# A change to a kernel

A Trainium2 kernel in raw Bass. Each change is traced through the code before it is run; then its result is given, and at the end why.

## The inputs

From the reference program:

~~~python
D_MODEL = 1024
BATCH = 1
SEQ = 256
DEPTH = 2
HEAD_DIM = 64
CONV_CH = D_MODEL // 4
FOX_HEADS = (D_MODEL // 4) // HEAD_DIM
DIL_HEADS = (D_MODEL // 2) // HEAD_DIM
FOX_W = FOX_HEADS * HEAD_DIM
DIL_W = DIL_HEADS * HEAD_DIM
CONV_K = 31
DIL_CONFIGS = ((128, 1), (512, 4), (2048, 16))
BLK = 128
ROPE_THETA = 10000.0
D_FF = 2816
ALPHA = (2 * DEPTH) ** 0.25
BETA = (8 * DEPTH) ** -0.25
LN_EPS = 1e-5
FORGET_BIAS_CENTER = 3.0
IN_WIDTHS = (CONV_CH, CONV_CH, FOX_W, FOX_W, FOX_W, FOX_HEADS, DIL_W, DIL_W, DIL_W)
IN_COLS = sum(IN_WIDTHS)
SPLIT_POINTS = tuple(int(v) for v in np.cumsum(IN_WIDTHS)[:-1])
kernel_name = "hymba_style_conv_fox_dilated_deepnorm"
_drawn_inputs = setup_inputs
def setup_inputs(seed: int = 0) -> dict:
    key = jax.random.key(seed)
    ks = jax.random.split(key, 12)
    f32 = jnp.float32
    x = jax.random.normal(ks[0], (BATCH, SEQ, D_MODEL), f32)
    w_in = jax.random.normal(ks[1], (DEPTH, D_MODEL, IN_COLS), f32) * D_MODEL ** -0.5
    w_o = jax.random.normal(ks[2], (DEPTH, D_MODEL, D_MODEL), f32) * (D_MODEL ** -0.5) * BETA
    forget_bias = FORGET_BIAS_CENTER + 0.5 * jax.random.normal(ks[3], (DEPTH, FOX_HEADS), f32)
    conv_w = jax.random.normal(ks[4], (DEPTH, CONV_K, CONV_CH), f32) * CONV_K ** -0.5
    conv_b = 0.02 * jax.random.normal(ks[5], (DEPTH, CONV_CH), f32)
    conv_ln_g = 1.0 + 0.02 * jax.random.normal(ks[6], (DEPTH, CONV_CH), f32)
    conv_ln_b = 0.02 * jax.random.normal(ks[7], (DEPTH, CONV_CH), f32)
    ffn_w_in = jax.random.normal(ks[8], (DEPTH, 2, D_MODEL, 2 * D_FF), f32) * D_MODEL ** -0.5
    ffn_w_out = jax.random.normal(ks[9], (DEPTH, 2, D_FF, D_MODEL), f32) * (D_FF ** -0.5) * BETA
    ln_g = 1.0 + 0.02 * jax.random.normal(ks[10], (DEPTH, 3, D_MODEL), f32)
    ln_b = 0.02 * jax.random.normal(ks[11], (DEPTH, 3, D_MODEL), f32)
    return {"x": x, "w_in": w_in, "w_o": w_o, "forget_bias": forget_bias,
            "conv_w": conv_w, "conv_b": conv_b, "conv_ln_g": conv_ln_g,
            "conv_ln_b": conv_ln_b, "ffn_w_in": ffn_w_in, "ffn_w_out": ffn_w_out,
            "ln_g": ln_g, "ln_b": ln_b}
def setup_inputs(seed=0):
    import zlib
    import numpy as np
    out = dict(_drawn_inputs(seed))
    spreads = {}
    factors = {'conv_b': 8.0, 'conv_ln_g': 22.221, 'conv_ln_b': 22.446, 'forget_bias': 26.488}
    for name, (base, spread) in spreads.items():
        noise = np.random.default_rng([zlib.crc32(name.encode()), seed]).standard_normal(out[name].shape)
        drawn = base * np.exp(spread * noise) if base else spread * noise
        out[name] = __import__('jax').numpy.asarray(drawn.astype(out[name].dtype))
    for name, factor in factors.items():
        out[name] = (out[name] * factor).astype(out[name].dtype)
    return out
~~~

## The kernel

This version passes the check below. Parts that the changes do not touch are left out, as marked.

~~~python
from contextlib import ExitStack
import numpy as np
import concourse.bass as bass
from concourse import mybir
F32 = mybir.dt.float32
F32R = mybir.dt.float32r
ALU = mybir.AluOpType
ACT = mybir.ActivationFunctionType
AX = mybir.AxisListType
P = 128
SEQ, D, DEPTH = 256, 1024, 2
T = SEQ // P
KT = D // P
BANK = 512
HALVES = D // BANK
HD = 64
CONV_CH, FOX_H, DIL_H, CONV_K = 256, 4, 8, 31
CB = CONV_CH // P
D_FF = 2816
CHUNK = 256
NCH = D_FF // CHUNK
ALPHA = (2 * DEPTH) ** 0.25
SCALE = (0.5, 1.0, 0.5)
EPS = 1e-5
MASKED = -(2.0 ** 100)
COL_CONV, COL_FQK, COL_FV = 0, 512, 1024
COL_CQ = COL_FV + FOX_H * HD + FOX_H
COL_CK, COL_CV = COL_CQ + DIL_H * HD, COL_CQ + 2 * DIL_H * HD
FVF = FOX_H * HD + FOX_H
FFN_UNITS = 3 * NCH
MIX_UNITS = 15
BASE = {0: 0, 1: FFN_UNITS, 2: FFN_UNITS + MIX_UNITS}
UNITS = 2 * FFN_UNITS + MIX_UNITS
RING = 3
UNIT = 4 * BANK
SLOT = KT * FVF
assert UNITS % RING == 0 and all(b % RING == 0 for b in BASE.values()) and SLOT >= UNIT
SLOTS = [("head", 0), ("head", 1), ("head", 2), ("head", 3), ("head", 4), ("head", 5), ("fq", 0), ("fk", 0),
         ("head", 6), ("head", 7), ("conv", 0), ("head", 8), ("head", 9), ("convy", 0), ("head", 10),
         ("head", 11)]
CONV_SLOT = SLOTS.index(("conv", 0))
STEPS = len(SLOTS) + 2
HEADS = DIL_H + FOX_H
FILL = {0: [(8, 0, 0), (8, 0, 1)], 1: [(8, 1, 0)], 2: [(8, 1, 1), (9, 0, 0)], 3: [(9, 0, 1)],
# ... lines 45 to 48 left out
TAIL = [(14, 0, 0), (14, 0, 1), (13, 1, 1), (14, 1, 0), (14, 1, 1)]
HI_AT = {1: 10, 3: 11, 6: 12, 10: 13, 12: 14, 15: 15}
FQK_AT = {4: 0, 5: 1}
FV_AT = {6: 0, 8: 1}
LF_STEP = 9
BEGIN_AT = {7: 0, 9: 1}
FREES_AT = {0: 7, 8: 10}
WO_KT = {11: (4, 5), 12: (6, 7), 13: (0, 1), 14: (2, 3)}
Y_KT = (4, 5, 6, 7, 2, 3)
RSTD_AT, RSTD_CONV = (0, 4, 6), 2
EARLY = P
CAUSAL = 3 * P
TAPS_AT = {}
# ... lines 62 to 80 left out
    def tri(m):
        return np.concatenate([m[0:P, 0:P], m[P:, :]], axis=1)
    le = (np.arange(P)[:, None] <= np.arange(P)[None, :]).astype(np.float32)
    after = tri((q > k).astype(np.float32))
# ... lines 85 to 87 left out
def trunk(nc, x, w_in, w_o, ffn_in, ffn_out, ln_gb, conv_wb, rows, consts, out):
    with ExitStack() as ctx:
        def sb(name, shape, dt=F32):
            return ctx.enter_context(nc.sbuf_tensor(name, shape, dt))
        def sem(name):
            return ctx.enter_context(nc.semaphore(name))
        raw = sb("raw", [P, RING, SLOT])
        w_hi = sb("w_hi", [P, RING, SLOT], F32R)
        w_lo = sb("w_lo", [P, RING, SLOT], F32R)
        xn = sb("xn", [P, T, D])
        xT_hi = sb("xT_hi", [P, KT, SEQ], F32R)
        xT_lo = sb("xT_lo", [P, KT, SEQ], F32R)
# ... lines 100 to 109 left out
        cst = sb("cst", [P, consts.shape[1]])
# ... lines 111 to 144 left out
        bank = [ctx.enter_context(nc.psum_tensor(f"bank{i}", [P, BANK], F32)) for i in range(4)]
        ybank = [ctx.enter_context(nc.psum_tensor(f"ybank{i}", [P, BANK], F32)) for i in range(4)]
# ... lines 147 to 157 left out
        def counted(name, n):
            s = sem(name)
            per[name] = n
            return s
        raw_loaded = [counted(f"raw_loaded{i}", 32 * UNITS // RING) for i in range(RING)]
        hi_done = counted("hi_done", UNITS)
        lo_done = counted("lo_done", UNITS)
        unit_used = counted("unit_used", UNITS)
        gu_done = counted("gu_done", 2 * NCH * T)
# ... lines 167 to 179 left out
        xn_ready = counted("xn_ready", 3 * T * HALVES)
        xT_psum = counted("xT_psum", 3 * T * HALVES)
        xT_hi_done = counted("xT_hi_done", 3 * T * HALVES)
        xT_ready = counted("xT_ready", 3 * T * HALVES)
# ... lines 184 to 208 left out
        yaT_hi_done = counted("yaT_hi_done", 1)
        yaT_ready = counted("yaT_ready", 1)
        s_done = counted("s_done", HEADS)
        mx_ready = counted("mx_ready", HEADS)
        exp_done = counted("exp_done", HEADS)
        rden_done = counted("rden_done", HEADS)
        p_ready = counted("p_ready", HEADS)
        pT_psum = counted("pT_psum", HEADS)
        pT_ready = counted("pT_ready", HEADS)
        pv_done = counted("pv_done", HEADS)
        y_hi_done = counted("y_hi_done", HEADS // 2)
        y_ready = counted("y_ready", HEADS // 2)
        x0_loaded = sem("x0_loaded")
        x1_loaded = sem("x1_loaded")
        cst_loaded = sem("cst_loaded")
        tables_loaded = sem("tables_loaded")
        setup_done = sem("setup_done")
        pool_setup = sem("pool_setup")
        loads_begun = sem("loads_begun")
        stored = sem("stored")
        def count(s, l, k):
            return l * per[s.name] + k
        def unit_count(l, u):
            return l * UNITS + u + 1
        def slot_load(l, u_static, c=0):
            return (l * (UNITS // RING) + u_static // RING + c + 1) * 32
        block = ctx.enter_context(nc.Block())
        @block.sync
        def _(eng):
            w_in_v = w_in.rearrange("l (k p) n -> l p k n", p=P)
            ffn_in_v = ffn_in.rearrange("l w (k p) (g n) -> (l w) g p k n", p=P, g=2)
            ffn_out_v = ffn_out.rearrange("l w (k p) n -> (l w) p k n", p=P)
            w_o_v = w_o.rearrange("l (k p) n -> l p k n", p=P)
            ln_gb_v = ln_gb.rearrange("l j n -> (l j) n")
            def wait_apart(semaphore, value):
                eng.wait_ge(semaphore, value)
                eng.sem_inc(loads_begun, 1)
            def wait_slot(l, u):
                wait_apart(lo_done, unit_count(l, u))
            def load_ffn_in(l, w, u_static, u, half, c):
                wait_slot(l, u)
                s = u_static % RING
                for g in range(2):
                    dst = raw[:, s, 0:UNIT].rearrange("p (k g n) -> p k g n", k=4, g=2)[:, :, g, :]
                    src = ffn_in_v[bass.ds(2 * l + w, 1), g, :, 4 * half:4 * half + 4, bass.ds(c * CHUNK, CHUNK)]
                    eng.dma_start(dst, src.rearrange("a p k n -> (a p) k n")).then_inc(raw_loaded[s], 16)
            def load_ffn_out(l, w, u_static, u, c):
                wait_slot(l, u)
                s = u_static % RING
                for j in range(2):
                    dst = raw[:, s, 0:UNIT].rearrange("p (k n) -> p k n", k=2)[:, j, :]
                    src = ffn_out_v[bass.ds(2 * l + w, 1), :, bass.ds(2 * c + j, 1), :]
                    eng.dma_start(dst, src.rearrange("a p k n -> (a p) (k n)")).then_inc(raw_loaded[s], 16)
            def load_gb(l, j):
                wait_apart(xn_ready, count(xn_ready, l, 4 * j + 4))
                eng.dma_start(gb[:, :, :].rearrange("p a n -> p (a n)"),
                              ln_gb_v[bass.ds(3 * l + j, 1), :].broadcast_to([P, 2 * D])).then_inc(gb_loaded, 16)
            def ffn(l, w):
                b = BASE[2 * w]
                load_ffn_in(l, w, b, b, 0, 0)
                load_ffn_in(l, w, b + 1, b + 1, 1, 0)
                with eng.Fori(1, NCH) as c:
                    load_ffn_in(l, w, b + 2, b + 3 * c - 1, 0, c)
                    load_ffn_in(l, w, b + 3, b + 3 * c, 1, c)
                    load_ffn_out(l, w, b + 4, b + 3 * c + 1, c - 1)
                load_gb(l, 2 * w)
                load_ffn_out(l, w, b + FFN_UNITS - 1, b + FFN_UNITS - 1, NCH - 1)
            def load_unit(l, u, view, source):
                wait_slot(l, BASE[1] + u)
                k = source.shape[1] // 2
                for j in range(2):
                    eng.dma_start(view[:, j * k:j * k + k, :], source[:, j * k:j * k + k, :])\
                       .then_inc(raw_loaded[u % RING], 16)
            def mixer(l):
                w_l = w_in_v[bass.ds(l, 1)].rearrange("a p k n -> (a p) k n")
                o_l = w_o_v[bass.ds(l, 1)].rearrange("a p k n -> (a p) k n")
                for g, col in enumerate((COL_CONV, COL_CQ, COL_CK, COL_CV, COL_FQK)):
                    for half in range(2):
                        u = 2 * g + half
                        view = raw[:, u % RING, 0:UNIT].rearrange("p (k n) -> p k n", k=4)
                        load_unit(l, u, view, w_l[:, 4 * half:4 * half + 4, col:col + BANK])
                    if g == 0:
                        eng.dma_start(small[:, :], rows[bass.ds(l, 1), 0, :].broadcast_to([P, rows.shape[2]]))\
                           .then_inc(small_loaded, 16)
                        eng.dma_start(cwb[:, :, :].rearrange("p c k -> p (c k)"),
                                      conv_wb[bass.ds(l, 1)].rearrange("a p n -> (a p) n")).then_inc(small_loaded, 16)
                load_gb(l, 1)
                view = raw[:, 10 % RING, :].rearrange("p (k n) -> p k n", k=KT)
                load_unit(l, 10, view, w_l[:, :, COL_FV:COL_FV + FVF])
                for u, (k0, _) in WO_KT.items():
                    view = raw[:, u % RING, 0:UNIT].rearrange("p (k n) -> p k n", k=2)
                    load_unit(l, u, view, o_l[:, k0:k0 + 2, :])
            eng.dma_start(xn[:, 0, :], x[0:P, :]).then_inc(x0_loaded, 16)
            eng.dma_start(cst[:, 0:EARLY], consts[:, 0:EARLY]).then_inc(cst_loaded, 16)
            for l in range(DEPTH):
                ffn(l, 0)
                mixer(l)
                ffn(l, 1)
            for t in range(T):
                eng.wait_ge(xn_ready, count(xn_ready, DEPTH, HALVES * (t + 1)))
                eng.dma_start(out[t * P:(t + 1) * P, :], xn[:, t, :]).then_inc(stored, 16)
            eng.wait_ge(stored, 16 * T)
        @block.tensor
        def _(eng):
            def wait_unit(l, u):
                eng.wait_ge(lo_done, unit_count(l, u) + RING)
            def frees(first, signal):
                if signal is not None:
                    first.then_inc(signal, 1)
            def transposes(dst, blocks, last_unit=None):
                for n, blk in enumerate(blocks):
                    m = eng.transpose(dst[:, n * P:(n + 1) * P], blk, ident)
                    if n == 0:
                        frees(m, last_unit)
                return m
            def stage_x(l, j, t):
                for h in range(HALVES):
                    if t > 0:
                        eng.wait_ge(xT_ready, count(xT_ready, l, 4 * j + h + 1))
                    eng.wait_ge(xn_ready, count(xn_ready, l, 4 * j + 2 * t + h + 1))
                    blocks = [xn[:, t, (4 * h + k) * P:(4 * h + k + 1) * P] for k in range(4)]
                    transposes(bank[2 + h], blocks, unit_used if t == h == 0 else None).then_inc(xT_psum, 1)
            def open_sums():
                eng.wait_ge(zeros_ready, 1)
                for y in ybank:
                    m = eng.matmul(y[:, :], ident, hid[:, :, :].rearrange("p t n -> p (t n)"), start=True, stop=True)
                m.then_inc(sum_open, 1)
            def project(dst, slot, half, t, width=BANK, kts=4, last_unit=None, parts=("hi", "lo"),
                        ks=None, onto=False):
                wh = w_hi[:, slot, 0:kts * width].rearrange("p (k n) -> p k n", k=kts)
# ... lines 339 to 352 left out
                return m
            def first_unit(l, j, t, dst):
                n = 4 * j + 2 * t + 1
                eng.wait_ge(xT_hi_done, count(xT_hi_done, l, n))
                project(dst, 0, 0, t, parts=("hi",))
                eng.wait_ge(xT_ready, count(xT_ready, l, n))
                return project(dst, 0, 0, t, parts=("lo",))
            def out_product(slot, aT, t, ends=None, last_unit=None, halves=range(HALVES)):
                aT_hi, aT_lo = aT
                wh = w_hi[:, slot, 0:UNIT].rearrange("p (k n) -> p k n", k=2)
                wl = w_lo[:, slot, 0:UNIT].rearrange("p (k n) -> p k n", k=2)
                tok = slice(t * P, (t + 1) * P)
                for h in halves:
                    dst, cols = ybank[2 * t + h][:, :], slice(h * BANK, (h + 1) * BANK)
                    for k in range(2):
                        m = eng.matmul(dst, aT_hi[:, k, tok], wh[:, k, cols], start=False, stop=False,
                                       skip_group_check=True)
                        if h == k == 0:
                            frees(m, last_unit)
                        eng.matmul(dst, aT_hi[:, k, tok], wl[:, k, cols], start=False, stop=False,
                                   skip_group_check=True)
                        m = eng.matmul(dst, aT_lo[:, k, tok], wh[:, k, cols], start=False,
                                       stop=ends is not None and k == 1, skip_group_check=True)
                    if ends is not None:
                        m.then_inc(ends, 1)
                return m
            def hidden_T(l, f, c):
                eng.wait_ge(h_ready, count(h_ready, l, (f + 1) * T + c * T))
                transposes(bank[0], [hid[:, t, j * P:(j + 1) * P] for j in range(2) for t in range(T)])\
                    .then_inc(hT_psum, 1)
            def ffn(l, w):
                b, f = BASE[2 * w], w * NCH
                s = [(b + n) % RING for n in range(RING)]
                for t in range(T):
                    stage_x(l, 2 * w, t)
                    if t == 0:
                        if l == w == 0:
                            open_sums()
                        wait_unit(l, b)
                    m = first_unit(l, 2 * w, t, bank[t][:, :])
                    if t == 0:
                        wait_unit(l, b + 1)
                    else:
                        m.then_inc(unit_used, 1)
                    eng.wait_ge(xT_ready, count(xT_ready, l, 8 * w + 2 * t + 2))
                    project(bank[t][:, :], s[1], 1, t).then_inc(gu_done, 1)
                def gate_up(c, last_unit=None):
                    if last_unit is None:
                        eng.wait_ge(h_ready, count(h_ready, l, f * T + c * T))
                    wait_unit(l, b + 3 * c - 1)
                    project(bank[2][:, :], s[2], 0, 0, last_unit=last_unit)
                    project(bank[3][:, :], s[2], 0, 1).then_inc(unit_used, 1)
                    hidden_T(l, f, c - 1)
                    wait_unit(l, b + 3 * c)
                    for t in range(T):
                        project(bank[2 + t][:, :], s[0], 1, t).then_inc(gu_done, 1)
                    wait_unit(l, b + 3 * c + 1)
                    eng.wait_ge(hT_ready, count(hT_ready, l, f + c))
                def chunk(c, last_unit=None):
                    gate_up(c, last_unit)
                    if last_unit is not None:
                        eng.wait_ge(sum_begun, count(sum_begun, l, 8 * w + T * HALVES))
                    out_product(s[1], hT[0], 0, last_unit=unit_used)
                    out_product(s[1], hT[0], 1).then_inc(unit_used, 1)
                chunk(1, unit_used)
                with eng.Fori(2, NCH - 1) as c:
                    chunk(c)
                gate_up(NCH - 1)
                out_product(s[1], hT[0], 0, last_unit=unit_used)
                hidden_T(l, f, NCH - 1)
                out_product(s[1], hT[0], 1, halves=(0,))
                wait_unit(l, b + FFN_UNITS - 1)
                eng.wait_ge(hT_ready, count(hT_ready, l, f + NCH))
                out_product(s[2], hT[1], 0, ends=y_done)
                out_product(s[1], hT[0], 1, halves=(1,)).then_inc(unit_used, 1)
                out_product(s[2], hT[1], 1, ends=y_done)
            def score_slot(l, s):
# ... lines 430 to 474 left out
            def probs_T(l, h):
                eng.wait_ge(p_ready, count(p_ready, l, h + 1))
                if h > 0:
                    eng.wait_ge(pT_ready, count(pT_ready, l, h))
                transposes(bank[2], [prob[:, h % 2, i * P:(i + 1) * P] for i in range(3)]).then_inc(pT_psum, 1)
            def values(l, h):
# ... lines 481 to 491 left out
                eng.matmul(bank[3][r, P:SEQ], v[:, 1, n * HD:(n + 1) * HD], probT[:, h % 2, SEQ:CAUSAL],
                           start=False, stop=True).then_inc(pv_done, 1)
            def fill(l, u, t, half):
                s = u % RING
                if t == half == 0:
                    wait_unit(l, BASE[1] + u)
                if u in (8, 9):
# ... lines 499 to 503 left out
                    elif t == half == 1:
                        m.then_inc(unit_used, 1)
                elif u == 10:
                    if t == half == 0:
# ... lines 508 to 512 left out
                else:
# ... lines 514 to 523 left out
                    if u < 14 and t == half == 1:
                        m.then_inc(unit_used, 1)
            def rotated_T(l, which, last_unit):
                for n in which:
                    eng.wait_ge(rope_ready, count(rope_ready, l, n + 1))
                    if n == 1:
                        eng.wait_ge(uT_ready, count(uT_ready, l, 1))
                    if n >= 2:
                        eng.wait_ge(qkT_ready, count(qkT_ready, l, n - 1))
                    transposes(bank[3 - n % T], [qk[:, n % T, p * P:(p + 1) * P] for p in range(4)],
                               last_unit if n % T == 0 else None).then_inc(qk_psum, 1)
            def mixer(l):
                b = BASE[1]
                for t in range(T):
                    stage_x(l, 1, t)
                    if t == 0:
                        wait_unit(l, b)
                    m = first_unit(l, 1, t, bank[t][:, :])
                    if t == T - 1:
                        m.then_inc(unit_used, 1)
                    else:
                        wait_unit(l, b + 1)
                    eng.wait_ge(xT_ready, count(xT_ready, l, 4 + 2 * t + 2))
                    project(bank[t][:, :], 1, 1, t).then_inc(proj_done, 1)
                for g, dst in enumerate((ybank[0:2], ybank[2:4], bank[0:2]), 1):
                    if g == 3:
                        eng.wait_ge(u_ready, count(u_ready, l, T))
                    for half in range(2):
                        u = 2 * g + half
                        wait_unit(l, b + u)
                        for t in range(T):
                            m = project(dst[t][:, :], u % RING, half, t,
                                        last_unit=unit_used if g == 1 and half == t == 0 else None)
                            if half == 1:
                                m.then_inc(proj_done, 1)
                        if half == 0:
                            m.then_inc(unit_used, 1)
                        if g == 3 and half == 0:
                            rotated_T(l, range(2, 4), None)
                    if g == 1:
                        eng.wait_ge(u_ready, count(u_ready, l, T))
                        transposes(bank[2], [conv_u[:, t, cb * P:(cb + 1) * P] for cb in range(CB) for t in range(T)],
                                   unit_used).then_inc(uT_psum, 1)
                    elif g == 2:
                        rotated_T(l, range(2), unit_used)
                eng.wait_ge(setup_done, 3)
                for s in range(STEPS):
                    if s < len(SLOTS):
                        score_slot(l, s)
                    if 0 <= s - 1 < len(SLOTS) and SLOTS[s - 1][0] == "head":
                        probs_T(l, SLOTS[s - 1][1])
                    if 0 <= s - 2 and SLOTS[s - 2][0] == "head":
                        values(l, SLOTS[s - 2][1])
                    for part in FILL[s]:
                        fill(l, *part)
                for part in TAIL:
                    fill(l, *part)
            eng.sem_inc(unit_used, RING - 1)
            eng.wait_ge(cst_loaded, 16)
            for l in range(DEPTH):
                ffn(l, 0)
                mixer(l)
                ffn(l, 1)
        @block.scalar
        def _(eng):
            def split_hi(l, b, u, c=0):
                s = (b + u) % RING
                width = SLOT if b == BASE[1] and u == 10 and isinstance(c, int) else UNIT
                eng.wait_ge(raw_loaded[s], slot_load(l, b + u, c))
                eng.wait_ge(unit_used, unit_count(l, b + u + 3 * c))
                eng.activation(w_hi[:, s, 0:width], raw[:, s, 0:width], ACT.Copy).then_inc(hi_done, 1)
            def stage_hi(l, j, tiles):
                for t in tiles:
                    for h in range(HALVES):
                        eng.wait_ge(xT_psum, count(xT_psum, l, 4 * j + 2 * t + h + 1))
                        eng.activation(xT_hi[:, 4 * h:4 * h + 4, t * P:(t + 1) * P],
                                       bank[2 + h][:, :].rearrange("p (k n) -> p k n", k=4), ACT.Copy)\
                           .then_inc(xT_hi_done, 1)
            def begin_sum(l, j, t):
                if j == 1 and t == 0:
                    eng.wait_ge(fqk_ready, count(fqk_ready, l, T))
                elif j == 1:
                    eng.wait_ge(fv_ready, count(fv_ready, l, T))
                    eng.wait_ge(fz_ready, count(fz_ready, l, T))
                elif l == j == 0:
                    eng.wait_ge(sum_open, 1)
                for h in range(HALVES):
                    eng.wait_ge(xn_ready, count(xn_ready, l, 4 * j + 2 * t + h + 1))
                    eng.activation(ybank[2 * t + h][:, :], xn[:, t, h * BANK:(h + 1) * BANK], ACT.Copy,
                                   scale=ALPHA / SCALE[j]).then_inc(sum_begun, 1)
            def silu(l, f, c, t, b0=2):
                eng.wait_ge(gu_done, count(gu_done, l, f * T + t + 1 + c * T))
                eng.activation(gate[:, t, :], bank[b0 + t][:, 0:CHUNK], ACT.Silu).then_inc(gate_ready, 1)
            def hidden_hi(l, f, c, buf=0):
                eng.wait_ge(hT_psum, count(hT_psum, l, f + 1 + c))
                eng.activation(hT[buf][0], bank[0][:, :].rearrange("p (k n) -> p k n", k=2), ACT.Copy)\
                   .then_inc(hT_hi_done, 1)
            def ffn(l, w):
                b, f = BASE[2 * w], w * NCH
                first, last = l == w == 0, l == DEPTH - 1 and w == 1
                if first:
                    split_hi(l, b, 0)
                stage_hi(l, 2 * w, (0,))
                if first:
                    split_hi(l, b, 1)
                split_hi(l, b, 2)
                stage_hi(l, 2 * w, (1,))
                silu(l, f, 0, 0, 0)
                split_hi(l, b, 3)
                silu(l, f, 0, 1, 0)
                split_hi(l, b, 4)
                for t in range(T):
                    begin_sum(l, 2 * w, t)
                def chunk(c):
                    hidden_hi(l, f, c - 1)
                    split_hi(l, b, 2, c)
                    silu(l, f, c, 0)
                    silu(l, f, c, 1)
                with eng.Fori(1, NCH - 1) as c:
                    chunk(c)
                    split_hi(l, b, 3, c)
                    split_hi(l, b, 4, c)
                chunk(NCH - 1)
                if not last:
                    split_hi(l, b, 3, NCH - 1)
                hidden_hi(l, f, NCH - 1, 1)
                if not last:
                    split_hi(l, b, 4, NCH - 1)
            def mixer(l):
# ... lines 653 to 667 left out
                for n in range(2 * T):
# ... lines 669 to 673 left out
                    eng.activation(dst[:, :, t * P:(t + 1) * P], bank[3 - t][:, :].rearrange("p (k n) -> p k n", k=4),
                                   ACT.Copy, scale=HD ** -0.5 if n < T else 1.0).then_inc(qkT_ready, 1)
                split_hi(l, b, 9)
                for t in range(T):
                    eng.wait_ge(proj_done, count(proj_done, l, 3 * T + t + 1))
                    eng.activation(cv[:, t, :], bank[t][:, :], ACT.Copy).then_inc(cv_ready, 1)
                for s in range(STEPS):
                    if 0 <= s - 1 < len(SLOTS) and SLOTS[s - 1][0] == "head":
                        h = SLOTS[s - 1][1]
                        eng.wait_ge(pT_psum, count(pT_psum, l, h + 1))
                        eng.activation(probT[:, h % 2, :], bank[2][:, 0:CAUSAL], ACT.Copy).then_inc(pT_ready, 1)
                    kind, h = SLOTS[s] if s < len(SLOTS) else ("none", 0)
                    sc = bank[s % 2]
# ... lines 687 to 692 left out
                    elif kind in ("fq", "fk"):
# ... lines 694 to 696 left out
                        eng.activation(dst[:, :, :], sc[:, :].rearrange("p (k n) -> p k n", k=2), ACT.Copy,
                                       scale=HD ** -0.5 if kind == "fq" else 1.0).then_inc(qkT_ready, 1)
                    elif kind == "convy":
                        eng.wait_ge(yaT_psum, count(yaT_psum, l, 1))
                        eng.activation(yT_hi[:, 0:CB, :], sc[:, :].rearrange("p (k n) -> p k n", k=CB), ACT.Copy)\
                           .then_inc(yaT_hi_done, 1)
                    if s in FQK_AT:
                        t = FQK_AT[s]
                        eng.wait_ge(proj_done, count(proj_done, l, 4 * T + t + 1))
                        eng.activation(fqk[:, t, :], ybank[t][:, :], ACT.Copy).then_inc(fqk_ready, 1)
                    if s in FV_AT:
                        t = FV_AT[s]
                        eng.wait_ge(proj_done, count(proj_done, l, 5 * T + t + 1))
                        eng.activation(fv[:, t, :], ybank[2 + t][:, 0:FOX_H * HD], ACT.Copy).then_inc(fv_ready, 1)
                    if s == LF_STEP:
                        eng.wait_ge(fe_ready, count(fe_ready, l, 1))
# ... lines 713 to 715 left out
                    if s == CONV_SLOT + 1:
                        eng.wait_ge(cln_ready, count(cln_ready, l, T))
                        eng.activation(yb[:, :, :], ya[:, :, :], ACT.Silu).then_inc(ya_ready, 1)
                    if s in BEGIN_AT:
                        begin_sum(l, 1, BEGIN_AT[s])
                    if s in HI_AT:
                        split_hi(l, b, HI_AT[s])
                    if s >= 2 and SLOTS[s - 2][0] == "head" and SLOTS[s - 2][1] % 2:
                        pair = SLOTS[s - 2][1] // 2
                        eng.wait_ge(pv_done, count(pv_done, l, 2 * pair + 2))
                        eng.activation(yT_hi[:, Y_KT[pair], :], bank[3][:, 0:SEQ], ACT.Copy).then_inc(y_hi_done, 1)
                split_hi(l, b, 16)
            eng.wait_ge(pool_setup, 1)
            eng.activation(warm[:, :], minus_half[:, :], ACT.Silu)
            for l in range(DEPTH):
                ffn(l, 0)
                mixer(l)
                ffn(l, 1)
        @block.vector
        def _(eng):
            def split_lo(l, b, u, c=0):
                s = (b + u) % RING
                width = SLOT if b == BASE[1] and u == 10 and isinstance(c, int) else UNIT
                eng.wait_ge(hi_done, count(hi_done, l, b + u + 1 + 3 * c))
                eng.tensor_tensor(w_lo[:, s, 0:width], raw[:, s, 0:width], w_hi[:, s, 0:width].bitcast(F32),
                                  ALU.subtract).then_inc(lo_done, 1)
            def stage_lo(l, j, t):
                for h in range(HALVES):
                    eng.wait_ge(xT_hi_done, count(xT_hi_done, l, 4 * j + 2 * t + h + 1))
                    part = (slice(None), slice(4 * h, 4 * h + 4), slice(t * P, (t + 1) * P))
                    eng.tensor_tensor(xT_lo[part], bank[2 + h][:, :].rearrange("p (k n) -> p k n", k=4),
                                      xT_hi[part].bitcast(F32), ALU.subtract).then_inc(xT_ready, 1)
            def wait_apart(semaphore, value, n):
                eng.wait_ge(semaphore, value)
                eng.memset(carrier[:, n:n + 1], 0.0)
            def layer_norm(l, j, next_unit):
                def step(t, k):
                    return count(ln_step, l, 5 * (T * j + t) + k)
                for t in range(T):
                    for h in range(HALVES):
                        eng.wait_ge(y_done, count(y_done, l, HALVES * (T * j + t) + h + 1))
                        eng.bn_stats(stats[:, t, h, :], ybank[2 * t + h][:, :]).then_inc(ln_step, 1)
                    wait_apart(ln_step, step(t, 2), t)
# ... lines 759 to 764 left out
                    for h in range(HALVES):
                        cols = slice(h * BANK, (h + 1) * BANK)
                        eng.scalar_tensor_tensor(xn[:, t, cols], ybank[2 * t + h][:, :], mv[:, t, 0:1], gb[:, 0, cols],
                                                 ALU.subtract, ALU.mult).then_inc(ln_step, 1)
                    eng.wait_ge(rstd_ready, count(rstd_ready, l, RSTD_AT[j] + t + 1))
                    for h in range(HALVES):
                        cols = slice(h * BANK, (h + 1) * BANK)
                        eng.wait_ge(ln_step, step(t, 4 + h))
                        eng.scalar_tensor_tensor(xn[:, t, cols], xn[:, t, cols], rstd[:, t:t + 1], gb[:, 1, cols],
                                                 ALU.mult, ALU.add).then_inc(xn_ready, 1)
                    if next_unit is not None:
                        if t == 0:
                            split_lo(l, 0, next_unit)
                        stage_lo(l, j + 1, t)
            def gated(l, f, c, t, b0=2):
                eng.wait_ge(gate_ready, count(gate_ready, l, f * T + t + 1 + c * T))
                eng.tensor_tensor(hid[:, t, :], gate[:, t, :], bank[b0 + t][:, CHUNK:2 * CHUNK], ALU.mult)\
                   .then_inc(h_ready, 1)
            def hidden_lo(l, f, c, buf=0):
                hi, lo = hT[buf]
                eng.wait_ge(hT_hi_done, count(hT_hi_done, l, f + 1 + c))
                eng.tensor_tensor(lo, bank[0][:, :].rearrange("p (k n) -> p k n", k=2), hi.bitcast(F32),
                                  ALU.subtract).then_inc(hT_ready, 1)
            def ffn(l, w):
                b, f = BASE[2 * w], w * NCH
                last = l == DEPTH - 1 and w == 1
                if l == w == 0:
                    split_lo(l, b, 0)
                    stage_lo(l, 0, 0)
                    split_lo(l, b, 1)
                    stage_lo(l, 0, 1)
                split_lo(l, b, 2)
                gated(l, f, 0, 0, 0)
                split_lo(l, b, 3)
                gated(l, f, 0, 1, 0)
                split_lo(l, b, 4)
                def chunk(c):
                    hidden_lo(l, f, c - 1)
                    split_lo(l, b, 2, c)
                    gated(l, f, c, 0)
                    gated(l, f, c, 1)
                with eng.Fori(1, NCH - 1) as c:
                    chunk(c)
                    split_lo(l, b, 3, c)
                    split_lo(l, b, 4, c)
                chunk(NCH - 1)
                hidden_lo(l, f, NCH - 1, 1)
                if not last:
                    split_lo(l, b, 3, NCH - 1)
                layer_norm(l, 2 * w, None if last else (UNITS if w else BASE[1]) + 1)
            def gated_conv_input(l, t):
                eng.wait_ge(egate_ready, count(egate_ready, l, t + 1))
                eng.tensor_tensor(conv_u[:, t, :], bank[t][:, 0:CONV_CH], egate[:, t, :], ALU.mult)\
                   .then_inc(u_ready, 1)
            def rope(l, n):
# ... lines 820 to 831 left out
                if n >= T:
                    eng.wait_ge(rope_mul, count(rope_mul, l, n + 1))
                    eng.memset(src[:, 0:FVF], 0.0).then_inc(fv_zeroed, 1)
            def taps(l, which):
                for k in which:
                    for cb in range(CB):
                        src, w = uT[:, cb, k:k + SEQ], cwb[:, cb, k:k + 1]
                        if k == 0:
                            eng.tensor_scalar(acc[:, cb, :], src, w, cwb[:, cb, CONV_K:CONV_K + 1], ALU.mult, ALU.add)\
                               .then_inc(conv_step, 1)
                        else:
                            eng.wait_ge(conv_step, count(conv_step, l, CB * (k - 1) + cb + 1))
                            eng.scalar_tensor_tensor(acc[:, cb, :], src, w, acc[:, cb, :], ALU.mult, ALU.add)\
                               .then_inc(conv_step, 1)
            def conv_norm_first(l):
                src = bank[CONV_SLOT % 2]
                eng.wait_ge(convT_psum, count(convT_psum, l, 1))
                for t in range(T):
                    eng.bn_stats(stats[:, t, 0, :], src[:, t * CONV_CH:(t + 1) * CONV_CH]).then_inc(cln_step, 1)
                for t in range(T):
                    wait_apart(cln_step, count(cln_step, l, t + 1), T + t)
                    eng.bn_aggr(mv[:, t, :], stats[:, t, 0, :]).then_inc(cln_step, 1)
                for t in range(T):
                    eng.wait_ge(cln_step, count(cln_step, l, T + t + 1))
                    eng.tensor_scalar(vareps[:, t:t + 1], mv[:, t, 1:2], EPS, None, ALU.add).then_inc(var_ready, 1)
                    eng.scalar_tensor_tensor(ya[:, t, :], src[:, t * CONV_CH:(t + 1) * CONV_CH], mv[:, t, 0:1], conv_g,
                                             ALU.subtract, ALU.mult).then_inc(cln_step, 1)
                for t in range(T):
                    eng.wait_ge(rstd_ready, count(rstd_ready, l, RSTD_CONV + t + 1))
# ... lines 861 to 863 left out
            def log_gates(l):
                eng.wait_ge(fl_ready, count(fl_ready, l, 2))
                eng.scalar_tensor_tensor(lf[:, :, :], fz[:, :, :], 0.0, fl[:, :, :], ALU.min, ALU.subtract)\
                   .then_inc(lf_ready, 1)
                eng.wait_ge(lf_ready, count(lf_ready, l, 1))
                for h in range(FOX_H):
                    for t, cols in enumerate((slice(0, P), slice(P, CAUSAL))):
                        e = eng.tensor_scalar(lg[:, h, cols], tri_after[:, cols], lf[:, t, h:h + 1], None, ALU.mult)
                e.then_inc(lg_ready, 1)
            def row_max(l, s, h):
                eng.wait_ge(s_done, count(s_done, l, h + 1))
                for t, cols in enumerate((slice(0, P), slice(P, CAUSAL))):
                    e = eng.tensor_reduce(negmax[:, h % 2, t:t + 1], bank[s % 2][:, cols], AX.X, ALU.max, negate=True)
                e.then_inc(mx_ready, 1)
            def normalise(l, h):
                eng.wait_ge(exp_done, count(exp_done, l, h + 1))
                eng.reciprocal(rden[:, h % 2, :], den[:, h % 2, :]).then_inc(rden_done, 1)
                eng.wait_ge(rden_done, count(rden_done, l, h + 1))
                for t, cols in enumerate((slice(0, P), slice(P, CAUSAL))):
                    e = eng.tensor_scalar(prob[:, h % 2, cols], prob[:, h % 2, cols], rden[:, h % 2, t:t + 1], None,
                                          ALU.mult)
                e.then_inc(p_ready, 1)
            def y_split_lo(l, s):
                if s >= 2 and SLOTS[s - 2][0] == "head" and SLOTS[s - 2][1] % 2:
                    pair = SLOTS[s - 2][1] // 2
                    eng.wait_ge(y_hi_done, count(y_hi_done, l, pair + 1))
                    eng.tensor_tensor(yT_lo[:, Y_KT[pair], :], bank[3][:, 0:SEQ], yT_hi[:, Y_KT[pair], :].bitcast(F32),
                                      ALU.subtract).then_inc(y_ready, 1)
            def mixer(l):
                b = BASE[1]
                eng.wait_ge(setup_done, 3)
                split_lo(l, b, 2)
                for t in range(T):
                    gated_conv_input(l, t)
                    split_lo(l, b, 3 + t)
                split_lo(l, b, 5)
                rope(l, 0)
                rope(l, 1)
                split_lo(l, b, 6)
                eng.wait_ge(small_loaded, count(small_loaded, l, 32))
                eng.wait_ge(uT_ready, count(uT_ready, l, 1))
                taps(l, range(1))
                taps(l, TAPS_AT["unit", 5])
                split_lo(l, b, 7)
                rope(l, 2)
                taps(l, TAPS_AT["unit", 6][:2])
                rope(l, 3)
                taps(l, TAPS_AT["unit", 6][2:])
                split_lo(l, b, 8)
                taps(l, TAPS_AT["unit", 7])
                split_lo(l, b, 9)
                for s in range(STEPS):
                    kind, h = SLOTS[s] if s < len(SLOTS) else ("none", 0)
                    if kind == "head":
                        row_max(l, s, h)
                    y_split_lo(l, s - 1)
                    step_taps = TAPS_AT.get(("step", s), ())
                    taps(l, step_taps[:1])
                    if kind == "head":
                        normalise(l, h)
                    taps(l, step_taps[1:])
                    if s in FV_AT:
                        t = FV_AT[s]
                        eng.wait_ge(fv_ready, count(fv_ready, l, t + 1))
                        eng.tensor_tensor(fz[:, t, :], ybank[2 + t][:, FOX_H * HD:FVF], fbias, ALU.add)\
                           .then_inc(fz_ready, 1)
                    if s == LF_STEP - 1:
                        eng.wait_ge(fz_ready, count(fz_ready, l, T))
                        eng.scalar_tensor_tensor(fe[:, :, :], fz[:, :, :], -1.0, fz[:, :, :], ALU.mult, ALU.min)\
                           .then_inc(fe_ready, 1)
                    if s == LF_STEP + 1:
                        log_gates(l)
                    if s == CONV_SLOT:
                        conv_norm_first(l)
                    if kind == "convy":
                        eng.wait_ge(yaT_hi_done, count(yaT_hi_done, l, 1))
                        eng.tensor_tensor(yT_lo[:, 0:CB, :], bank[s % 2][:, :].rearrange("p (k n) -> p k n", k=CB),
                                          yT_hi[:, 0:CB, :].bitcast(F32), ALU.subtract).then_inc(yaT_ready, 1)
                    if s - 1 in HI_AT:
                        split_lo(l, b, HI_AT[s - 1])
                y_split_lo(l, STEPS - 1)
                layer_norm(l, 1, BASE[2] + 1)
            eng.sem_inc(lo_done, RING)
            eng.memset(hid[:, :, :], 0.0).then_inc(zeros_ready, 1)
            eng.memset(uT[:, :, 0:CONV_K - 1], 0.0)
            for l in range(DEPTH):
                ffn(l, 0)
                mixer(l)
                ffn(l, 1)
        @block.gpsimd
        def _(eng):
            def deviations(l, base):
                for t in range(T):
                    eng.wait_ge(var_ready, count(var_ready, l, base + t + 1))
                    eng.tensor_tensor(rstd[:, t:t + 1], vareps[:, t:t + 1], minus_half[:, t:t + 1], ALU.pow)\
                       .then_inc(rstd_ready, 1)
            eng.memset(minus_half[:, :], -0.5).then_inc(pool_setup, 1)
            eng.wait_ge(pool_setup, 1)
            eng.wait_ge(x0_loaded, 16)
            eng.sem_inc(xn_ready, HALVES)
            eng.wait_ge(raw_loaded[0], 32)
            eng.dma_start(xn[:, 1, :], x[P:SEQ, :]).then_inc(x1_loaded, 16)
            eng.wait_ge(x1_loaded, 16)
            eng.sem_inc(xn_ready, HALVES)
            eng.wait_ge(raw_loaded[2], 32)
            eng.dma_start(cst[:, EARLY:], consts[:, EARLY:]).then_inc(tables_loaded, 16)
            eng.wait_ge(tables_loaded, 16)
            eng.tensor_copy(ident_r[:, :], ident).then_inc(setup_done, 1)
            eng.tensor_copy(mask_hi[:, :, :], masks.rearrange("p (m n) -> p m n", m=2)).then_inc(setup_done, 1)
            eng.wait_ge(setup_done, 2)
            eng.tensor_tensor(mask_lo[:, :], masks[:, 0:CAUSAL], mask_hi[:, 0, :].bitcast(F32), ALU.subtract)\
               .then_inc(setup_done, 1)
            for l in range(DEPTH):
                deviations(l, RSTD_AT[0])
                for n in range(2 * T):
                    eng.wait_ge(rope_mul, count(rope_mul, l, n + 1))
                    if n >= T:
                        eng.wait_ge(qk_psum, count(qk_psum, l, n - T + 1))
                    eng.tensor_tensor(qk[:, n % T, :], rope_c[:, :], rope_s[:, :], ALU.add).then_inc(rope_ready, 1)
                deviations(l, RSTD_CONV)
                deviations(l, RSTD_AT[1])
                deviations(l, RSTD_AT[2])
def kernel(**inputs):
# ... lines 987 to 1001 left out
    args = [nc.dram_tensor(k, v.shape, mybir.dt.from_np(v.dtype), kind="ExternalInput").ap() for k, v in arrays.items()]
    out = nc.dram_tensor("out_dram", (SEQ, D), F32, kind="ExternalOutput").ap()
# ... lines 1004 to 1007 left out
~~~

## The check

Each version is built for the chip and then run in the instruction-level simulator with its race detector on. The run must end, and the outputs must be finite and agree with the reference within bounds. A version can fail by a data race, a semaphore race, a deadlock, NaN or inf, wrong values, a read of memory that it has not written, or a refusal by the build. The simulator fills memory that was never written with NaN and refuses most reads of bytes that still belong to an earlier tile. The race detector takes semaphore waits and drains, with what follows from them, as order. Queue order serves between TensorE's matmuls and transposes, except in the row-tile case below; on another engine it does not order a compute instruction's write after an earlier compute instruction's read, whatever the distance. It also counts as data races, when nothing orders them, two engines on one PSUM bank and 32-partition quadrant, reads included; two matmuls from different row tiles of one tiling mode into one bank and quadrant; and two Pool instructions in which different Q7 cores both read or both write the same 16 partitions, the cores being counted from each operand's start partition. A wait on an engine's compute instruction covers its earlier compute instructions. Most reads of SBUF or PSUM bytes last written under another tensor's name are refused, padding included.

## Change 1, to the kernel above

~~~diff
--- before.py
+++ after.py
@@ -218,8 +218,10 @@
         pv_done = counted("pv_done", HEADS)
         y_hi_done = counted("y_hi_done", HEADS // 2)
         y_ready = counted("y_ready", HEADS // 2)
-        x0_loaded = sem("x0_loaded")
-        x1_loaded = sem("x1_loaded")
+        x_loaded = [sem(f"x_loaded{n}") for n in range(T * HALVES)]
+        piece_loaded = [sem(f"piece_loaded{n}") for n in range(8)]
+        piece_hi = sem("piece_hi")
+        piece_lo = sem("piece_lo")
         cst_loaded = sem("cst_loaded")
         tables_loaded = sem("tables_loaded")
         setup_done = sem("setup_done")
@@ -231,7 +233,7 @@
         def unit_count(l, u):
             return l * UNITS + u + 1
         def slot_load(l, u_static, c=0):
-            return (l * (UNITS // RING) + u_static // RING + c + 1) * 32
+            return (l * (UNITS // RING) + u_static // RING + c + 1 - (u_static % RING < 2)) * 32
         block = ctx.enter_context(nc.Block())
         @block.sync
         def _(eng):
@@ -265,8 +267,9 @@
                               ln_gb_v[bass.ds(3 * l + j, 1), :].broadcast_to([P, 2 * D])).then_inc(gb_loaded, 16)
             def ffn(l, w):
                 b = BASE[2 * w]
-                load_ffn_in(l, w, b, b, 0, 0)
-                load_ffn_in(l, w, b + 1, b + 1, 1, 0)
+                if l + w > 0:
+                    load_ffn_in(l, w, b, b, 0, 0)
+                    load_ffn_in(l, w, b + 1, b + 1, 1, 0)
                 with eng.Fori(1, NCH) as c:
                     load_ffn_in(l, w, b + 2, b + 3 * c - 1, 0, c)
                     load_ffn_in(l, w, b + 3, b + 3 * c, 1, c)
@@ -298,8 +301,19 @@
                 for u, (k0, _) in WO_KT.items():
                     view = raw[:, u % RING, 0:UNIT].rearrange("p (k n) -> p k n", k=2)
                     load_unit(l, u, view, o_l[:, k0:k0 + 2, :])
-            eng.dma_start(xn[:, 0, :], x[0:P, :]).then_inc(x0_loaded, 16)
-            eng.dma_start(cst[:, 0:EARLY], consts[:, 0:EARLY]).then_inc(cst_loaded, 16)
+            def load_x(t):
+                for h in range(HALVES):
+                    cols = slice(h * BANK, (h + 1) * BANK)
+                    eng.dma_start(xn[:, t, cols], x[t * P:(t + 1) * P, cols]).then_inc(x_loaded[2 * t + h], 16)
+            def load_pieces(u):
+                src = ffn_in[0, 0].rearrange("(k p) (g n) -> p k g n", p=P, g=2)
+                for k in range(4):
+                    dst = raw[:, u, k * BANK:(k + 1) * BANK].rearrange("p (g n) -> p g n", g=2)
+                    eng.dma_start(dst, src[:, 4 * u + k, :, 0:CHUNK]).then_inc(piece_loaded[4 * u + k], 16)
+            load_x(0)
+            load_pieces(0)
+            load_x(1)
+            load_pieces(1)
             for l in range(DEPTH):
                 ffn(l, 0)
                 mixer(l)
@@ -380,14 +394,41 @@
                 eng.wait_ge(h_ready, count(h_ready, l, (f + 1) * T + c * T))
                 transposes(bank[0], [hid[:, t, j * P:(j + 1) * P] for j in range(2) for t in range(T)])\
                     .then_inc(hT_psum, 1)
+            def wait_piece(piece, whole, u, k, first=0):
+                if k < 3:
+                    eng.wait_ge(piece, 3 * u + k + 1)
+                else:
+                    eng.wait_ge(whole, u + 1 + first)
+            def pieces(u, t):
+                tok = slice(t * P, (t + 1) * P)
+                for k in range(4):
+                    kk, cols = 4 * u + k, slice(k * BANK, (k + 1) * BANK)
+                    eng.wait_ge(xT_hi_done, 2 * t + u + 1)
+                    wait_piece(piece_hi, hi_done, u, k)
+                    eng.matmul(bank[t][:, :], xT_hi[:, kk, tok], w_hi[:, u, cols], start=kk == 0, stop=False)
+                    eng.wait_ge(xT_ready, 2 * t + u + 1)
+                    eng.matmul(bank[t][:, :], xT_lo[:, kk, tok], w_hi[:, u, cols], start=False, stop=False)
+                    wait_piece(piece_lo, lo_done, u, k, RING)
+                    m = eng.matmul(bank[t][:, :], xT_hi[:, kk, tok], w_lo[:, u, cols], start=False,
+                                   stop=kk == KT - 1)
+                return m
+            def first_pieces():
+                for t in range(T):
+                    stage_x(0, 0, t)
+                    if t == 0:
+                        open_sums()
+                    m = pieces(0, t)
+                m.then_inc(unit_used, 1)
+                for t in range(T):
+                    pieces(1, t).then_inc(gu_done, 1)
             def ffn(l, w):
                 b, f = BASE[2 * w], w * NCH
                 s = [(b + n) % RING for n in range(RING)]
-                for t in range(T):
+                if l == w == 0:
+                    first_pieces()
+                for t in range(T if l + w > 0 else 0):
                     stage_x(l, 2 * w, t)
                     if t == 0:
-                        if l == w == 0:
-                            open_sums()
                         wait_unit(l, b)
                     m = first_unit(l, 2 * w, t, bank[t][:, :])
                     if t == 0:
@@ -592,6 +633,12 @@
                 eng.wait_ge(raw_loaded[s], slot_load(l, b + u, c))
                 eng.wait_ge(unit_used, unit_count(l, b + u + 3 * c))
                 eng.activation(w_hi[:, s, 0:width], raw[:, s, 0:width], ACT.Copy).then_inc(hi_done, 1)
+            def pieces_hi(u):
+                for k in range(4):
+                    cols = slice(k * BANK, (k + 1) * BANK)
+                    eng.wait_ge(piece_loaded[4 * u + k], 16)
+                    eng.activation(w_hi[:, u, cols], raw[:, u, cols], ACT.Copy)\
+                       .then_inc(piece_hi if k < 3 else hi_done, 1)
             def stage_hi(l, j, tiles):
                 for t in tiles:
                     for h in range(HALVES):
@@ -621,13 +668,14 @@
             def ffn(l, w):
                 b, f = BASE[2 * w], w * NCH
                 first, last = l == w == 0, l == DEPTH - 1 and w == 1
-                if first:
-                    split_hi(l, b, 0)
                 stage_hi(l, 2 * w, (0,))
                 if first:
-                    split_hi(l, b, 1)
+                    pieces_hi(0)
+                    stage_hi(l, 2 * w, (1,))
+                    pieces_hi(1)
                 split_hi(l, b, 2)
-                stage_hi(l, 2 * w, (1,))
+                if not first:
+                    stage_hi(l, 2 * w, (1,))
                 silu(l, f, 0, 0, 0)
                 split_hi(l, b, 3)
                 silu(l, f, 0, 1, 0)
@@ -725,6 +773,7 @@
                         eng.wait_ge(pv_done, count(pv_done, l, 2 * pair + 2))
                         eng.activation(yT_hi[:, Y_KT[pair], :], bank[3][:, 0:SEQ], ACT.Copy).then_inc(y_hi_done, 1)
                 split_hi(l, b, 16)
+            eng.dma_start(cst[:, 0:EARLY], consts[:, 0:EARLY]).then_inc(cst_loaded, 16)
             eng.wait_ge(pool_setup, 1)
             eng.activation(warm[:, :], minus_half[:, :], ACT.Silu)
             for l in range(DEPTH):
@@ -739,6 +788,15 @@
                 eng.wait_ge(hi_done, count(hi_done, l, b + u + 1 + 3 * c))
                 eng.tensor_tensor(w_lo[:, s, 0:width], raw[:, s, 0:width], w_hi[:, s, 0:width].bitcast(F32),
                                   ALU.subtract).then_inc(lo_done, 1)
+            def pieces_lo(u):
+                for k in range(4):
+                    cols = slice(k * BANK, (k + 1) * BANK)
+                    if k < 3:
+                        eng.wait_ge(piece_hi, 3 * u + k + 1)
+                    else:
+                        eng.wait_ge(hi_done, u + 1)
+                    eng.tensor_tensor(w_lo[:, u, cols], raw[:, u, cols], w_hi[:, u, cols].bitcast(F32), ALU.subtract)\
+                       .then_inc(piece_lo if k < 3 else lo_done, 1)
             def stage_lo(l, j, t):
                 for h in range(HALVES):
                     eng.wait_ge(xT_hi_done, count(xT_hi_done, l, 4 * j + 2 * t + h + 1))
@@ -789,10 +847,10 @@
                 b, f = BASE[2 * w], w * NCH
                 last = l == DEPTH - 1 and w == 1
                 if l == w == 0:
-                    split_lo(l, b, 0)
                     stage_lo(l, 0, 0)
-                    split_lo(l, b, 1)
+                    pieces_lo(0)
                     stage_lo(l, 0, 1)
+                    pieces_lo(1)
                 split_lo(l, b, 2)
                 gated(l, f, 0, 0, 0)
                 split_lo(l, b, 3)
@@ -959,12 +1017,10 @@
                        .then_inc(rstd_ready, 1)
             eng.memset(minus_half[:, :], -0.5).then_inc(pool_setup, 1)
             eng.wait_ge(pool_setup, 1)
-            eng.wait_ge(x0_loaded, 16)
-            eng.sem_inc(xn_ready, HALVES)
-            eng.wait_ge(raw_loaded[0], 32)
-            eng.dma_start(xn[:, 1, :], x[P:SEQ, :]).then_inc(x1_loaded, 16)
-            eng.wait_ge(x1_loaded, 16)
-            eng.sem_inc(xn_ready, HALVES)
+            for n in range(T * HALVES):
+                eng.wait_ge(x_loaded[n], 16)
+                eng.sem_inc(xn_ready, 1)
+            eng.wait_ge(cst_loaded, 16)
             eng.wait_ge(raw_loaded[2], 32)
             eng.dma_start(cst[:, EARLY:], consts[:, EARLY:]).then_inc(tables_loaded, 16)
             eng.wait_ge(tables_loaded, 16)
~~~

### Trace

1. The hunks, in the diff's order.
 - Semaphores: `x0_loaded` and `x1_loaded` go; `x_loaded[4]`, `piece_loaded[8]`, `piece_hi` and `piece_lo` come.
 - `slot_load`: one load (32) less for slots 0 and 1.
 - sync `ffn`: the loads of units 0 and 1 of the first ffn go, with their two `wait_slot` calls.
 - sync start: `load_x` writes `xn` by halves; `load_pieces` writes `raw` slots 0 and 1 in 512-column pieces; the `cst` early load leaves.
 - tensor: `wait_piece`, `pieces` and `first_pieces`, on banks 0 and 1, replace the first loop.
 - scalar: `pieces_hi`, a new order in `ffn`, and the early `cst` DMA.
 - vector: `pieces_lo`, and a new order in `ffn`.
 - gpsimd: four single increments of `xn_ready`; a new wait on `cst_loaded`; the wait on `raw_loaded[0]` goes.

2. Do the `slot_load` counts agree with the loads? `UNITS` is 2*33+15 = 81, so each slot gets 27 units per layer.
 - Slots 0 and 1 miss one load in layer 0. Unit 3 (slot 0): 0+1+0+1-1 = 1, value 32, its first `raw_loaded[0]` pair.
 - Unit 2 (slot 2): 1-0 = 1, value 32.
 - In the loop, `split_hi(l, b, 3, c)` with c=5 is unit 18, load 6 of the slot counting from unit 3: 1+5+1-1 = 6.
 - The end of layer 0: b=48, u=3, c=10 is layer 1's unit 0. 51//3+10+1-1 = 27; the real loads are 26 in layer 0 plus one.
 - Layer 1, static unit 3: 27+1+1-1 = 28, that is 26 plus units 0 and 3.
 The comparison is a static Python bool subtracted from an int or from an expression in `c`; `b + 3 * c - 1` already subtracts an int. The counts hold.

3. Removed waits on sync. `load_ffn_in` for units 0 and 1 waited for `lo_done` 1 and 2, both supplied by `eng.sem_inc(lo_done, RING)`. Nothing had used those slots, so `load_pieces` needs no wait. Unit 2 still waits for `lo_done` 3. Unit 3, which overwrites `raw` slot 0, waits for `lo_done` 4. That value comes from the k=3 subtraction of `pieces_lo(0)`, after pieces 0 to 2 on the same engine. Each vector piece first waits for the scalar copy, which waits for `piece_loaded[k]` at 16. So all four DMAs and all reads of the slot precede the new load. Unit 4 in slot 1 needs 5, from `pieces_lo(1)`. `loads_begun` has no printed waiter.

4. Layout. The old view was `"p (k g n)"` with k=4, g=2, so k occupies 512 columns as gate 256, up 256. `load_pieces` writes `raw[:, u, k*512:(k+1)*512]` as (g n) from `src[:, 4*u+k, :, 0:256]`. That is [128, 2, 256] on both sides, chunk c=0 of layer 0, w=0, rows (4u+k)*128+p. The bytes are identical. The four pieces cover 0:2048, which is `UNIT`.

5. `xn`. Pieces n=0..3 are (t0,h0), (t0,h1), (t1,h0), (t1,h1), and gpsimd raises `xn_ready` to n+1 after `x_loaded[n]` reaches 16. Each DMA has its own semaphore, which the Trainium skill asks for when transfers are in flight together. `stage_x` waits for 2t+h+1, and its transposes read the half h. The total is 4, as before, so `count(xn_ready, ...)` elsewhere is unaffected. Vector's later increments follow `y_done`, which is behind PE's waits.

6. `cst`. The DMA now sits first on the scalar queue. The Trainium skill counts ACT with SP as an HWDGE issuer, and this DMA has neither cast nor accumulate. PE waits for `cst_loaded` 16 before using `ident`. gpsimd reads `ident` into `ident_r` after its own new wait. `cst[:, EARLY:]` is disjoint. gpsimd's wait for `raw_loaded[2]` 32 is fed by unit 2, whose load needs only `lo_done` 3. No cycle arises.

7. Can the new start deadlock?
 - PE: `stage_x` t=0 needs `xn_ready` 1, 2, and raises `xT_psum` to 2. `open_sums` needs `zeros_ready`, an early vector memset.
 - Scalar: `stage_hi` (0,) gives `xT_hi_done` 1, 2; `pieces_hi(0)` gives `piece_hi` 1..3 and `hi_done` 1, waiting only for DMAs.
 - Vector: `stage_lo` t=0 gives `xT_ready` 1, 2; `pieces_lo(0)` gives `piece_lo` 1..3, `lo_done` 4.
 - PE `pieces(0,0)`: needs `xT_hi_done` 1, `xT_ready` 1, those pieces, and at k=3 `hi_done` 1 and `lo_done` 0+1+3 = 4. All arrive.
 - `stage_x` t=1 then feeds scalar `stage_hi` (1,) (`xT_psum` 3, 4) and vector `stage_lo` t=1. `pieces(0,1)` needs 3 and 3.
 - `pieces_hi(1)` and `pieces_lo(1)` give 4..6, `hi_done` 2 and `lo_done` 5; `pieces(1,0)` and `(1,1)` need xT values 2 and 4. All engines advance.

8. Does scalar's swap of `stage_hi` and `split_hi(2)` matter later? In the first ffn `stage_hi` (1,) now precedes `pieces_hi(1)`. In the others the order is `stage_hi` 0, `split_hi` 2, `stage_hi` 1, exactly the former one. `split_hi(2)` wants `unit_used` 3: PE's `sem_inc` of 2 plus the first transpose of `stage_x`.

9. Reuse of weight slots. `pieces(0,1)` ends with `unit_used` 4, what `split_hi` of unit 3 waits for; all slot 0 reads by PE are earlier. Slot 1 is read by `pieces(1,*)`; unit 4 waits for 5, incremented by the first matmul of `project(bank[2], ...)` in `gate_up(1)`, after those reads. `w_lo` writes follow `hi_done`, hence the same wait.

10. PSUM. Bank 0 opens at kk=0 in `pieces(0,0)` and stays open while bank 1 opens in `pieces(0,1)` and `stage_x` writes banks 2 and 3. Does a `start` there clear bank 0's bits? By the Trainium skill the zero region is one 2 KiB bank, and each of these tensors fills its own bank. kk=4 therefore adds, and `stop` comes at kk=7. Each kk does hi·hi, lo·hi and hi·lo, the three split products. Scalar reads bank 0 only after `gu_done` 1, from the last matmul of `pieces(1,0)`; PE is then on bank 1. `gate_up(1)` writes banks 2 and 3 without an `h_ready` wait, but `pieces(1,1)` waited for `xT_ready` 4, after both readers. `hidden_T` overwrites bank 0 after `h_ready`.

11. Operands inside `xT`. kk=4u+k lies in half u, and the waits 2t+u+1 name exactly that half and tile. Scalar may write the t=1 columns while PE reads t=0; the bytes differ. `hid` zeros are read by `open_sums` before any `gu_done`, so `gated` overwrites them in order. The new matmuls use the same F32R tensors and 512-column width.

12. Semaphore producers: `piece_hi` and `hi_done` by scalar only, `piece_lo` and `lo_done` by vector only, waits monotone. Twelve semaphores are added net; the left-out declarations prevent an exact total, but nothing printed approaches the 256 on the core, of which some are reserved. SBUF does not grow.

13. Forecast: no fault stands. The riskiest access is sync's reload of `raw` slot 0 with unit 3 over the piecewise load, closed by `wait_slot` on `lo_done` 4 and the `.then_inc(piece_lo if k < 3 else lo_done, 1)` line. The remaining doubt is a check on interleaved open groups or a left-out line. The version should pass.

Verdict before the run: it passes the check (chance of passing: 90 in 100).

### Result

The version passed the check.

## Why change 1 passed

A near version failed with a data race:

~~~text
RaceCondition: Single-core race (core 0)
READ(cst) without proper synchronization with prior op WRITE(cst) that updates cst_loaded to 16, but this READ only waited on cst_loaded >= 0. The prior op is SDMA packets on HWDGE queue of Activation (qActDynamicHW) engines 0,1,2,3,4,5,6,7,8,9,10,11,12,13,14,15 (#0 on engine 0).
Prior Instruction I-3440 : ACT DMACopy out=[dt.float32@cst_set:[[1728, 128], [1, 128]]] in=[dt.float32@in_consts_set:[[1728, 128], [1, 128]]] queue=qActDynamicHW mode=Copy oob_is_err=True cce_op=AluOpType.bypass single_packet=False ant_dge_precooked=True  update:S[cst_loaded]+=16
[cut]
~~~

From that version to this one:

~~~diff
--- before.py
+++ after.py
@@ -1021,4 +1021,5 @@
                 eng.wait_ge(x_loaded[n], 16)
                 eng.sem_inc(xn_ready, 1)
+            eng.wait_ge(cst_loaded, 16)
             eng.wait_ge(raw_loaded[2], 32)
             eng.dma_start(cst[:, EARLY:], consts[:, EARLY:]).then_inc(tables_loaded, 16)
~~~

The weakest place is the move of the early constants. `cst[:, 0:EARLY]` was loaded on the sync queue and is now the first DMA on the scalar queue. The tensor engine has `eng.wait_ge(cst_loaded, 16)`, but that orders only the tensor engine. The Pool engine also reads `ident`, in `eng.tensor_copy(ident_r[:, :], ident)`. Its other waits before that copy, on `pool_setup`, `x_loaded`, `raw_loaded[2]` and `tables_loaded`, concern its own memset and transfers on the sync queue or its own. None depends on the scalar queue's transfer or on the tensor engine.

The line that keeps it right is the Pool wait `eng.wait_ge(cst_loaded, 16)`, the only line added from the near version. Without it, the message reports a read of `cst` that "only waited on cst_loaded >= 0", against the `qActDynamicHW` write of 128 columns. The reader is cut off; it is likely the `ident_r` copy. The deciding rule is the message's: a read must come after a wait for the writing DMA's semaphore, or after something from which that DMA's completion follows.

In the earlier kernel, sync issued the same transfer before the `raw` loads that Pool waited for. Likely that order served. The Trainium skill says a semaphore increment lands after every earlier write of that SDMA engine, and these 128-partition transfers use all 16 engines.

The trace in hindsight. The forecast was right. Step 6 decided it: "gpsimd reads `ident` into `ident_r` after its own new wait", the exact access and line of the near version's fault. It did not say what had ordered that read before the move, and step 13 ranked the reload of `raw` slot 0 as riskiest, though the near version's run points to `cst`. No step that bears on the result is false. Step 12's "waits monotone" does not hold for the tensor engine's wait values: it waits for `piece_hi` 1 to 3 in `pieces(0,0)` and again in `pieces(0,1)`, and for `xT_hi_done` 3 before 2. That is harmless, because these semaphores only rise. Recounted: 14 semaphores come and 2 go, net 12; slots 0 and 1 have 26 loads in layer 0; unit 3 waits for `lo_done` 4. That `ident` lies in `cst[:, 0:EARLY]` rests on a left-out line. The result settles step 13's doubts about interleaved open groups and left-out lines, for the build and simulator; a chip is not run.

To carry over. When a load moves to another engine's DMA queue, list every engine that reads its bytes and check that each waits for that load's own semaphore, or for something from which that load's completion follows; waits on later loads of the old queue no longer cover it.
